# A change to a kernel

A Trainium2 kernel in raw Bass. Each change is traced through the code before it is run; then its result is given, and at the end why.

## The inputs

From the reference program:

~~~python
D_MODEL = 1024
BATCH = 1
SEQ = 512
DEPTH = 2
N_MIXERS = 2
HEAD_DIM = 64
N_HEADS = D_MODEL // HEAD_DIM
N_KV_HEADS = N_HEADS // 4
GROUP = N_HEADS // N_KV_HEADS
Q_DIM = N_HEADS * HEAD_DIM
KV_DIM = N_KV_HEADS * HEAD_DIM
QKV_DIM = Q_DIM + 2 * KV_DIM
WINDOW = 128
BLOCK = 128
ROT_DIM = HEAD_DIM // 4
ROPE_THETA = 500000.0
CONV_CH = D_MODEL
CONV_WIDTH = 31
D_FF = 2816
FFN_RES_WEIGHT = 0.5
NORM_EPS = 1e-6
LN_EPS = 1e-5
N_ATTN_LAYERS = (DEPTH + 1) // 2
N_CONV_LAYERS = DEPTH // 2
kernel_name = "hybrid_swa_sink_conformer_conv_macaron"
_drawn_inputs = setup_inputs
def setup_inputs(seed: int = 0) -> dict:
    key = jax.random.key(seed)
    ks = jax.random.split(key, 20)
    def nrm(k, shape, scale):
        return jax.random.normal(k, shape, jnp.float32) * scale
    na, nc = N_ATTN_LAYERS, N_CONV_LAYERS
    return {
        "x": nrm(ks[0], (BATCH, SEQ, D_MODEL), 1.0),
        "norm_pre": 1.0 + nrm(ks[1], (DEPTH, 3, D_MODEL), 0.05),
        "norm_post": 1.0 + nrm(ks[2], (DEPTH, 3, D_MODEL), 0.05),
        "w_ffn_in": nrm(ks[3], (DEPTH, 2, D_MODEL, 2 * D_FF), D_MODEL ** -0.5),
        "w_ffn_out": nrm(ks[4], (DEPTH, 2, D_FF, D_MODEL), D_FF ** -0.5),
        "attn_w_qkv": nrm(ks[5], (na, D_MODEL, QKV_DIM), D_MODEL ** -0.5),
        "attn_b_qkv": nrm(ks[6], (na, QKV_DIM), 0.02),
        "attn_w_o": nrm(ks[7], (na, Q_DIM, D_MODEL), Q_DIM ** -0.5),
        "attn_b_o": nrm(ks[8], (na, D_MODEL), 0.02),
        "attn_sinks": nrm(ks[9], (na, N_HEADS), 0.5),
        "conv_w_pw1": nrm(ks[10], (nc, D_MODEL, 2 * CONV_CH), D_MODEL ** -0.5),
        "conv_b_pw1": nrm(ks[11], (nc, 2 * CONV_CH), 0.02),
        "conv_w_dw": nrm(ks[12], (nc, CONV_WIDTH, CONV_CH), CONV_WIDTH ** -0.5),
        "conv_b_dw": nrm(ks[13], (nc, CONV_CH), 0.02),
        "conv_ln_g": 1.0 + nrm(ks[14], (nc, CONV_CH), 0.05),
        "conv_ln_b": nrm(ks[15], (nc, CONV_CH), 0.02),
        "conv_w_pw2": nrm(ks[16], (nc, CONV_CH, D_MODEL), CONV_CH ** -0.5),
        "conv_b_pw2": nrm(ks[17], (nc, D_MODEL), 0.02),
    }
def setup_inputs(seed=0):
    import zlib
    import numpy as np
    out = dict(_drawn_inputs(seed))
    spreads = {}
    factors = {'attn_sinks': 3.917, 'conv_b_pw1': 4.851, 'conv_ln_b': 5.182, 'conv_b_pw2': 3.273}
    for name, (base, spread) in spreads.items():
        noise = np.random.default_rng([zlib.crc32(name.encode()), seed]).standard_normal(out[name].shape)
        drawn = base * np.exp(spread * noise) if base else spread * noise
        out[name] = __import__('jax').numpy.asarray(drawn.astype(out[name].dtype))
    for name, factor in factors.items():
        out[name] = (out[name] * factor).astype(out[name].dtype)
    return out
~~~

## The kernel

This version passes the check below. Parts that the changes do not touch are left out, as marked.

~~~python
from contextlib import ExitStack
import numpy as np
import concourse.bass as bass
from concourse import mybir
F32 = mybir.dt.float32
F32R = mybir.dt.float32r
BF16 = mybir.dt.bfloat16
ALU = mybir.AluOpType
ACT = mybir.ActivationFunctionType
AX = mybir.AxisListType
P = 128
D = 1024
T = 512
KD = D // P
# ... lines 15 to 17 left out
HEADS, KV, HD = 16, 4, 64
GROUP = HEADS // KV
ROT, THETA = HD // 4, 500000.0
NB = T // P
CW = 31
RING = 4
BLK = 8
SLOT = BLK * P
EPS, LN_EPS = 1e-6, 1e-5
PH = 4
# ... lines 28 to 33 stand in the diff
NAT = 2
CONVS = KD - NAT
EARLY = 4
SUBS = 6
HALF_WEIGHT = (0, 2, 3, 5)
FFN_SLOTS = 2 * KF + KD * len(FFN_GROUPS)
QKV_SLOTS, DOWN_SLOTS, PW1_SLOTS = 12, KD, 2 * KD
FFN0 = 0
QKV = FFN0 + FFN_SLOTS
# ... lines 43 to 50 left out
for _name, _n in (("pre", SUBS * KD), ("post", SUBS * KD), ("b_qk", 10), ("b_o", KD), ("b_pw1", 2 * KD),
                  ("ln_g", KD), ("ln_b", KD), ("b_pw2", KD),
# ... lines 53 to 55 left out
N_COLS = _at
# ... lines 57 to 59 left out
def build_program(nc, stream, xT, cols_in, rope_c, rope_s, ident_in, ident_b_in, mask_in, mats_in, conv_in,
                  u_dram, z_dram, outT):
    ctx = ExitStack()
    with ctx:
        def sb(name, shape, dt=F32):
            return ctx.enter_context(nc.sbuf_tensor(name, shape, dt))
        def sem(name):
            return ctx.enter_context(nc.semaphore(name))
# ... lines 68 to 74 left out
        G, U = sb("gate_tmp", [P, 2, T]), sb("up_tmp", [P, 2, T])
        ss = sb("sum_sq", [P, T])
        sq = sb("sq_tmp", [P, 2, T])
        r_pre = sb("r_pre", [P, T])
        cols = sb("cols", [P, N_COLS])
        rc, rs = sb("rope_cos", [P, T]), sb("rope_sin", [P, T])
# ... lines 81 to 84 left out
        qT = sb("qT", [P, KD, T])
        kT = sb("kT", [P, 2, T])
# ... lines 87 to 96 left out
        u = [Vf[:, i * T:(i + 1) * T] for i in range(2)]
        al = a_lo[:, :, :].bitcast(F32).rearrange("p a n -> p (a n)")
        ug = al[:, 0:2 * GROUPS * (PAD + NT)].rearrange("p (i g n) -> p i g n", i=2, g=GROUPS)
        conv_c = sb("conv_consts", [P, P + CONVS * GROUPS + NAT * (CW + 1) + P + PH - 1])
        same_q, b_dw = conv_c[:, 0:P], conv_c[:, P:P + CONVS * GROUPS]
        at = P + CONVS * GROUPS
        w_nat = [[conv_c[:, at + c * CW + i:at + c * CW + i + 1] for i in range(CW)] for c in range(NAT)]
        at += NAT * CW
        b_nat = [conv_c[:, at + c:at + c + 1] for c in range(NAT)]
        at += NAT
        phase = [conv_c[:, at + PH - 1 - q:at + PH - 1 - q + P] for q in range(PH)]
# ... lines 108 to 114 stand in the diff
        kf = kT[:, :, :].rearrange("p a n -> p (a n)")
        zg = [z.rearrange("p (g n) -> p g n", g=GROUPS) for z in
              (kf[:, 0:T], kf[:, T:2 * T], rc[:, :], rs[:, :], U[:, 1, :], G[:, 1, :])]
        zsq_sum, *zsq = [z.rearrange("p (g n) -> p g n", g=GROUPS) for z in (G[:, 0, :], U[:, 0, :], ss[:, :])]
        m0, dl, var = sb("mean_early", [P, NT]), sb("mean_rest", [P, NT]), sb("var", [P, NT])
        dl_sq, std = m0, var
        early = sq[:, 0, :].rearrange("p (j n) -> p j n", j=EARLY)
        y = qT
        yv = y[:, :, :].rearrange("p a n -> p (a n)")
        u_nat = [yv[:, NAT * T + c * (CW - 1 + T):NAT * T + (c + 1) * (CW - 1 + T)] for c in range(NAT)]
        nat_acc = [y[:, KD - NAT + c, :] for c in range(NAT)]
# ... lines 126 to 134 stand in the diff
        WO_BANKS = 4, 5
        A_LAST, B_LAST, BCAST_LAST = (6, 7, 0), (1, 2, 3), bank[0]
        OUT_BANKS = 6, 7, 1, 2
        PE_OUT, PE_FULL = len(OUT_BANKS), 2
        gains = [G[:, :, :].rearrange("p a n -> p (a n)")[:, k * P:(k + 1) * P] for k in range(PE_OUT)]
        last_sq = sq[:, 1, :], sq[:, 0, :], U[:, 0, :]
        def keys(n):
            return 2 * P if n else P
# ... lines 143 to 157 left out
        s_evac = sem("slot_evacuated")
# ... lines 159 to 164 left out
        s_bc, s_rpre = sem("rms_broadcast"), sem("r_pre_ready")
# ... lines 166 to 174 left out
        s_mats = [sem(f"tap_matrix_loaded{i}") for i in range(MATS)]
# ... lines 176 to 180 left out
        s_cv, s_zg = sem("group_convolved"), sem("z_groups_ready")
        s_early = sem("early_groups_added")
        s_tap, s_m0bc, s_nat = sem("tap_added"), sem("early_mean_broadcast"), sem("direct_chunk_centred")
        s_nsq, s_nsum = sem("direct_chunk_squared"), sem("direct_chunks_added")
        s_m0mm, s_m0, s_zc = sem("early_mean_summed"), sem("early_mean_ready"), sem("z_centred")
# ... lines 186 to 193 left out
        HALVES = slice(0, T // 2), slice(T // 2, T)
        def col(name, i):
            return cols[:, COLS[name] + i:COLS[name] + i + 1]
        def blk(ring, s, k, width=P):
            return ring[:, s, k * width:(k + 1) * width]
        block = ctx.enter_context(nc.Block())
        @block.sync
        def _(sp):
            PRE = SUBS * KD
            sp.dma_start(cols[:, 0:PRE], cols_in[:, 0:PRE]).then_inc(s_pre, 16)
            for k in range(KD):
                at = slice(k * P, (k + 1) * P)
                sp.dma_start(h[:, k, :], xT[at, :]).then_inc(s_h0[k], 16)
                sp.dma_start(first_raw[:, :, at], stream[0:RING, :, at].rearrange("s p n -> p s n")
                             ).then_inc(s_raw0[k], 16)
                if k == 2:
                    sp.dma_start(cols[:, PRE:], cols_in[:, PRE:]).then_inc(s_cols, 16)
            for s in range(RING):
                sp.dma_start(raw[:, s, :], stream[RING + s, :, :]).then_inc(s_raw[s], 16)
            def load(n, s):
                sp.wait_ge(s_lo, n + (1 - RING))
                sp.dma_start(raw[:, s, :], stream[bass.ds(n, 1), :, :].rearrange("a p n -> p (a n)")
                             ).then_inc(s_raw[s], 16)
            def loads(turn0, turn1):
                with sp.Fori(turn0, turn1) as i:
                    for s in range(RING):
                        load(RING * i + s, s)
# ... lines 221 to 237 stand in the diff
                sp.dma_start(by_groups(z_dram, i), zg[i]).then_inc(s_zd[i % 4], 16)
            def load_y(i):
                sp.wait_ge(s_zd[i % 4], 16 * (i // 4 + 1))
                sp.dma_start(y[:, NAT + i, :], z_dram[i, :, :]).then_inc(s_y[NAT + i], 16)
            conv_turn = (PW1 + 2 * RING) // RING
            loads(2, conv_turn)
            for j in range(KD):
                n = PW1 + 2 * RING + 2 * j
# ... lines 246 to 249 left out
                if j == 0:
                    sp.wait_ge(s_root, 3 * 4 + 1)
                    load_matrices(0)
                if j >= NAT:
                    store_u(j - NAT)
                    load_groups(j - NAT)
            load_matrices(CONVS - 1)
            for i in range(EARLY):
                store_z(i)
            sp.wait_ge(s_nat, NAT)
            for i in range(EARLY):
                load_y(i)
            store_z(4)
            sp.wait_ge(s_sqmm, 1)
# ... lines 264 to 267 left out
            def store(done, first, m, tok):
                sp.wait_ge(done, (SUBS - 1) * KD + m - first + 1)
                sp.dma_start(outT[m * P:(m + 1) * P, tok], h[:, m, tok]).then_inc(s_out, 16)
# ... lines 271 to 274 left out
            sp.wait_ge(s_out, 16 * (KD - PE_FULL + KD - PE_OUT + PE_OUT))
        @block.gpsimd
        def _(pool):
# ... lines 278 to 282 left out
            def swap(c, x):
                half = ROT // 2
                pool.wait_ge(s_qb, c + 1)
                for o in range(0, P, HD):
                    pool.dma_start(swapped[c][o:o + half, :], x[o + half:o + ROT, :]).then_inc(s_swap[c], 16)
                    pool.dma_start(swapped[c][o + half:o + ROT, :], x[o:o + half, :]).then_inc(s_swap[c], 16)
# ... lines 289 to 295 left out
            for i in range(2):
                nc.gpsimd.memset(ug[:, i, :, 0:PAD], 0.0).then_inc(s_zeros, 1)
# ... lines 298 to 301 left out
        def _(pe):
# ... lines 303 to 348 left out
            def four_slots(n0, x, out, hi_ready, lo_ready):
                for k in range(KD - 2):
                    pe.wait_ge(*hi_ready(k))
                    for s in range(RING):
                        if k == 0:
                            pe.wait_ge(s_lo, n0 + s + 1)
                            pe.wait_ge(s_evac, n0 + s - RING + 1)
# ... lines 356 to 366 left out
            def first_four(n0, sub):
# ... lines 368 to 370 left out
                def upper(k, tok):
                    for s in range(RING):
                        if k == 0 and tok == A:
                            pe.wait_ge(s_lo, n0 + s + 1)
                            if s == 0:
                                pe.wait_ge(s_evac0, 2 * sub)
                                pe.wait_ge(s_evac, n0 - RING)
                        for part in range(2):
                            nc.tensor.matmul(bank[FIRST_BANKS[s]][:, tok], w[KD * s + k][part], x_hi[:, k, tok],
                                             start=(k == 0 and tok == A and part == 0), stop=False,
                                             skip_group_check=True)
# ... lines 382 to 384 left out
                for k in range(KD):
# ... lines 386 to 389 left out
                    if k == 4:
                        pe.wait_ge(s_diag, 3 * sub)
                        pe.wait_ge(s_evac, n0)
# ... lines 393 to 429 left out
            def body(n, s):
                pe.wait_ge(s_lo, n + 1)
                pe.wait_ge(s_evac, n + (1 - RING))
# ... lines 433 to 441 left out
            def down_slot(n, s, blocks=KD, ready=None):
                pe.wait_ge(s_lo, n + 1)
                pe.wait_ge(s_evac, n + (1 - RING))
# ... lines 445 to 450 left out
            def last_slot(n, s, blocks=KD):
                pe.wait_ge(s_lo, n + 1)
                pe.wait_ge(s_evac, n + (1 - RING))
# ... lines 454 to 465 left out
            def last_two(n0, sub, blocks=KD):
# ... lines 467 to 473 left out
                pe.wait_ge(s_evac, n0 + 6)
                for i in range(2):
                    s = 2 + i
                    for k in range(blocks):
# ... lines 478 to 483 left out
                        if (i, k) == (1, 0):
                            pe.wait_ge(s_diag, 3 * sub + 2)
                            pe.wait_ge(s_rpre, sub + 1)
# ... lines 487 to 500 left out
            def last_three(n0, blocks):
                A, B = HALVES
                sub = SUBS - 1
                for i in range(3):
                    s = 1 + i
                    pe.wait_ge(s_lo, n0 + 6 + i)
                    if i == 2:
                        pe.wait_ge(s_evac, n0 + 5)
# ... lines 509 to 512 left out
                for i in range(3):
                    s = 1 + i
                    for k in range(blocks):
# ... lines 516 to 523 left out
                        if (i, k) == (1, 1):
                            pe.wait_ge(s_diag, 3 * sub + 2)
                            pe.wait_ge(s_rpre, sub + 1)
                            broadcast(BCAST, range(NB // 2)).then_inc(s_bc, 1)
                    last.then_inc(s_mm, 1)
            def output():
                A, B = HALVES
                sub, done = SUBS - 1, [0, 0]
                def residual(k, tok):
                    nc.tensor.matmul(bank[OUT_BANKS[k]][:, tok], ident[:, :], h[:, k, tok], start=True, stop=False,
                                     skip_group_check=True)
                def gained(k, half):
# ... lines 536 to 539 left out
                    nc.tensor.matmul(bank[OUT_BANKS[k]][:, tok], gains[k], f[:, k, tok], start=False, stop=True,
                                     skip_group_check=True).then_inc(s_sum, 1)
# ... lines 542 to 556 left out
                pe.wait_ge(s_evac, SLOTS)
# ... lines 558 to 574 left out
            def qkv(n0, sub):
# ... lines 576 to 579 left out
                for half in range(2):
                    n, s = n0 + 10 + half, 2 + half
                    pe.wait_ge(s_lo, n + 1)
                    for t in range(NB):
                        if half == 0 and t % 2 == 0:
                            pe.wait_ge(s_evac, n0 + 7 + t // 2)
# ... lines 586 to 597 left out
            def scores(t):
# ... lines 599 to 601 left out
                if t == 0:
                    pe.wait_ge(s_rpre, 2)
                if t == 1:
                    pe.wait_ge(s_evac, QKV + 10)
# ... lines 606 to 618 left out
            def attention():
# ... lines 620 to 628 left out
                def values(t):
# ... lines 630 to 632 left out
                    if t == 0:
                        pe.wait_ge(s_v, 2)
                        pe.wait_ge(s_evac, QKV + QKV_SLOTS)
# ... lines 636 to 666 left out
                        out_product(0, 1)
                    if t == steps - 2:
                        out_product(1, 2)
                    if t == steps - 1:
                        out_product(2, 4)
                values(steps - 1)
                out_product(4, KD)
                for m in range(2, KD - 2):
# ... lines 675 to 694 stand in the diff
                        ins = nc.tensor.matmul(out[:, 0:NT], same_q, src[:, g, :], start=(first and g == 0),
# ... lines 696 to 702 stand in the diff
                                                stop=(j == EARLY - 1))
                    last.then_inc(s_m0mm, 1)
                def sum_rest(j):
                    pe.wait_ge(s_zc, j + 1)
                    sum_groups(BCAST, zg[j], False, j == CONVS - 1).then_inc(s_dlmm, 1)
                def sum_direct(out, src, ready, first):
                    pe.wait_ge(s_nsum, ready)
                    for q in range(PH):
                        ins = nc.tensor.matmul(out[:, 0:NT], phase[q], src[:, q * NT:(q + 1) * NT],
                                               start=(first and q == 0), stop=False)
                    return ins
                def sum_squares(added):
                    if added:
                        pe.wait_ge(s_root, 3 * sub + 1)
                        sum_direct(STAT, nat_sq[0], 2, True)
                        pe.wait_ge(s_zsqadd, CONVS - 2)
                        sum_groups(STAT, zsq_sum, False, False)
                        return
                    pe.wait_ge(s_zsq, CONVS)
                    sum_groups(STAT, zsq[(CONVS - 1) % 2], False, True).then_inc(s_sqmm, 1)
                first_body(n0, sub)
                body(n0 + 6, 2)
                for i in range(EARLY):
                    for n in range(2 * i + 7, 2 * i + 9):
                        body(n0 + n, n % RING)
# ... lines 728 to 744 stand in the diff
                for q in range(PH):
                    ins = nc.tensor.matmul(out[:, q * NT:(q + 1) * NT], ident[:, q:q + 1].broadcast_to([P, P]),
                                           v[:, :], start=True, stop=True)
                return ins
            def layer_norm():
                pe.wait_ge(s_dl, 1)
                spread_phases(bank[6], dl).then_inc(s_lbc, 1)
                keep_warm(6, out=5)
# ... lines 753 to 769 left out
        @block.scalar
        def _(act):
# ... lines 772 to 789 left out
            def keep_r_pre(sub):
                act.wait_ge(s_bc, 3 * sub + 1)
                nc.scalar.activation(r_pre[:, :], BCAST[:, :], ACT.Copy).then_inc(s_rpre, 1)
            def sqrt_table():
                nc.scalar.activation(tiny[:, 0:1], eps[:, 0:1], ACT.Sqrt)
            def pair_steps(n, s, turn, q, chunk, first=False, second=True):
                if not first:
                    next_slot(n, s, turn)
                act.wait_ge(s_evac, n + 1)
# ... lines 799 to 804 left out
            def down(n0, last_of=None):
# ... lines 806 to 812 left out
                for m in range(KD - 3 if final else KD - 2):
# ... lines 814 to 818 left out
                    act.wait_ge(s_evac, n + 1)
# ... lines 820 to 837 left out
            def last_boundary():
# ... lines 839 to 847 left out
                for i in range(3):
                    act.wait_ge(s_evac, SLOTS - 2 + i)
# ... lines 850 to 861 left out
            def boundary(sub, n0):
                root_of(3 * sub + 2, slice(0, NB // 2))
                for k in range(KD):
                    act.wait_ge(s_ha, KD * sub + k + 1)
                    x_part(sub + 1, k, HALVES[0], s_xa)
                    if k == 1:
                        for i in range(2):
                            act.wait_ge(s_evac, n0 - 1 + i)
# ... lines 870 to 901 left out
            def qkv(n0):
                for c in range(QKV_SLOTS):
# ... lines 904 to 906 left out
                    if 1 <= c <= 10:
                        act.wait_ge(s_evac, n)
# ... lines 909 to 916 left out
            def exps(t):
# ... lines 918 to 920 left out
                for b in range(2):
                    for cc in range(2):
                        j = 2 * b + cc
                        nc.scalar.activation(prob[t % 2][:, j, 2 * P - keys(t // 4):],
                                             scored(bank[(4, 0)[t % 2] + b], t // 4)[:, cc, :], ACT.Exp,
                                             bias=neg_m[:, t % 2, j:j + 1], scale=HD ** -0.5,
                                             accum_out=row_sum[:, t % 2, j:j + 1])
                nc.scalar.activation(sink_e[:, t % 2, :], sink_in[:, t % 2, :], ACT.Exp).then_inc(s_exp, 1)
            def attention():
                def copy_blocks(t):
# ... lines 931 to 934 left out
                    nc.scalar.activation(probT[t % 2][:, kb0:, :], pair[:, kb0:, :], ACT.Copy).then_inc(s_tb, 1)
# ... lines 936 to 949 left out
            def conv(n0):
                def square(j):
                    act.wait_ge(s_zc, j + 1)
                    if j >= 3:
                        act.wait_ge(s_zsqadd, j - 2)
                    nc.scalar.activation(zsq[j % 2] if j else zsq_sum, zg[j], ACT.Square).then_inc(s_zsq, 1)
                for j in range(KD):
# ... lines 957 to 960 left out
                    act.wait_ge(s_evac, n + 1)
                    g = G[:, j % 2, :]
                    nc.scalar.activation(g, g, ACT.Sigmoid, bias=col("b_pw1", KD + j)).then_inc(s_sig, 1)
# ... lines 964 to 970 left out
                nc.scalar.activation(std[:, :], var[:, :], ACT.Sqrt, bias=eps[:, 1:2]).then_inc(s_lroot, 1)
                nc.scalar.activation(tiny[:, 1:2], eps[:, 0:1], ACT.Silu)
                for m in range(KD):
                    act.wait_ge(s_z, m + 1)
                    nc.scalar.activation(f[:, m, :].rearrange("p (n q) -> p q n", q=PH),
                                         y[:, m, :].rearrange("p (q n) -> p q n", q=PH), ACT.Silu,
                                         bias=col("ln_b", m), scale=col("ln_g", m)).then_inc(s_zact, 1)
# ... lines 978 to 982 left out
            for k in range(KD):
                at = slice(k * P, (k + 1) * P)
# ... lines 985 to 987 left out
                if k < KD - 1:
                    nc.scalar.activation(w_hi[:, :, at], first_raw[:, :, at], ACT.Copy).then_inc(s_hi0, 1)
                else:
                    for s in range(RING):
                        nc.scalar.activation(w_hi[:, s, at], first_raw[:, s, at], ACT.Copy).then_inc(s_hi, 1)
# ... lines 993 to 1010 left out
        def _(dve):
# ... lines 1012 to 1024 left out
            def invert(count, at=slice(0, NB)):
# ... lines 1026 to 1028 left out
                nc.vector.reciprocal(r_col[:, at], root_col[:, at]).then_inc(s_diag, 1)
# ... lines 1030 to 1034 left out
            def add_h_square(sub, k):
# ... lines 1036 to 1038 left out
                nc.vector.tensor_tensor(f[:, 0, :], f[:, 0, :], f[:, k, :], ALU.add).then_inc(s_hacc, 1)
            def scale_to(dst, out, n, rpre=None):
                dve.wait_ge(s_mm, n + 1)
                if rpre:
                    dve.wait_ge(s_rpre, rpre)
                nc.vector.tensor_tensor(dst, out[:, :], r_pre[:, :], ALU.mult).then_inc(s_evac, 1)
            def pair_steps(n, s, q, chunk, rpre, out, first=False, second=True):
# ... lines 1046 to 1050 left out
                dve.wait_ge(s_evac, n + 2)
# ... lines 1052 to 1064 left out
            def evacuate(n, s, m, how):
                dve.wait_ge(s_mm, n + 1)
                to_f(s, m, how).then_inc(s_evac, 1)
            def add_f_square(sub, m):
# ... lines 1069 to 1071 left out
                nc.vector.tensor_tensor(ss[:, :], ss[:, :], sq[:, m % 2, :], ALU.add).then_inc(s_facc, 1)
# ... lines 1073 to 1077 left out
            def down(n0, how, last_of=None):
# ... lines 1079 to 1093 left out
                if final:
                    add_f_square(sub, 4)
                    for i in range(3):
                        dve.wait_ge(s_mm0, 2 * sub + 1 + i)
                        to_f(A_LAST[i], 5 + i, how, HALVES[0]).then_inc(s_evac0, 1)
                        if i:
                            dve.wait_ge(s_fsq, 10 * sub + 5 + i)
                            dve.wait_ge(s_facc, 7 * sub + 3 + i)
                            nc.vector.tensor_tensor(ss[:, HALVES[0]], ss[:, HALVES[0]], last_sq[i - 1][:, HALVES[0]],
                                                    ALU.add).then_inc(s_facc, 1)
# ... lines 1104 to 1115 left out
            def add_residual(sub, k, tok, done):
                dve.wait_ge(s_dve, chain[0])
                nc.vector.scalar_tensor_tensor(out=h[:, k, tok], in0=f[:, k, tok], scalar=col("post", sub * KD + k),
                                               in1=h[:, k, tok], op0=ALU.mult, op1=ALU.add).then_inc(done, 1)
            def last_boundary():
# ... lines 1121 to 1123 left out
                def last_evacuated(i):
                    dve.wait_ge(s_mm, SLOTS - 2 + i)
                    to_f(B_LAST[i], 5 + i, "add", HALVES[1]).then_inc(s_evac, 1)
# ... lines 1127 to 1147 left out
            def boundary(sub, n0, how):
# ... lines 1149 to 1151 left out
                for k in range(KD):
                    scale_by_rms(k, A, BCAST)
                    add_residual(sub, k, A, s_ha)
                    if k == 1:
                        for i in range(2):
                            dve.wait_ge(s_mm, n0 - 1 + i)
                            to_f(B_BANKS[i], 6 + i, how, B).then_inc(s_evac, 1)
# ... lines 1159 to 1193 left out
            def qkv(n0):
                dve.wait_ge(s_const, CONSTS)
                def rotate(c):
# ... lines 1197 to 1200 left out
                    nc.vector.tensor_tensor(x, U[:, 0, :], U[:, 1, :], ALU.add).then_inc(s_rope, 1)
# ... lines 1202 to 1219 left out
                for t in range(NB):
                    nc.vector.scalar_tensor_tensor(out=V[:, t, :], in0=v_out(t),
                                                   scalar=r_col[:, t:t + 1],
                                                   in1=cols[:, COLS["b_v"]:COLS["b_v"] + 2 * P],
                                                   op0=ALU.mult, op1=ALU.add).then_inc(s_evac if t % 2 else s_v, 1)
# ... lines 1225 to 1240 left out
            def normalise(t):
# ... lines 1242 to 1245 left out
                for j in range(4):
                    at = slice(2 * P - keys(t // 4), 2 * P)
                    ins = nc.vector.tensor_scalar(prob[i][:, j, at], prob[i][:, j, at], den[:, i, j:j + 1], None,
                                                  ALU.mult)
                ins.then_inc(s_p, 1)
            def attention():
                def out_lo(t):
                    n, cp = divmod(t, 4)
                    at = slice(2 * cp, 2 * cp + 2), slice(n * P, (n + 1) * P)
                    dve.wait_ge(s_ohi, t + 1)
                    nc.vector.tensor_tensor(a_lo[:, at[0], at[1]],
                                            bank[2 + t % 2][:, 0:2 * P].rearrange("p (c q) -> p c q", c=2),
                                            a_hi[:, at[0], at[1]].bitcast(F32), ALU.subtract).then_inc(s_o, 1)
# ... lines 1259 to 1268 left out
            def conv(n0):
                def gate(j):
                    dve.wait_ge(s_sig, j + 1)
                    if j < NAT:
                        nc.vector.scalar_tensor_tensor(out=u_nat[j][:, CW - 1:], in0=U[:, j % 2, :],
                                                       scalar=col("b_pw1", j), in1=G[:, j % 2, :],
                                                       op0=ALU.add, op1=ALU.mult).then_inc(s_u, 1)
                        return
                    if j >= NAT + 2:
                        dve.wait_ge(s_ud[j % 2], 16 * ((j - NAT) // 2))
                    nc.vector.scalar_tensor_tensor(out=u[j % 2].rearrange("p (q n) -> p n q", q=PH),
                                                   in0=U[:, j % 2, :].rearrange("p (n q) -> p n q", q=PH),
# ... lines 1281 to 1286 stand in the diff
                                            m0[:, None, :].broadcast_to([P, GROUPS, NT]), ALU.subtract
# ... lines 1288 to 1301 stand in the diff
                                            ALU.subtract).then_inc(s_zc, 1)
                def add_squares(j):
                    dve.wait_ge(s_zsq, j + 1)
                    if j >= 2:
                        dve.wait_ge(s_zsqadd, j - 1)
                    nc.vector.tensor_tensor(zsq_sum, zsq_sum, zsq[j % 2], ALU.add).then_inc(s_zsqadd, 1)
                def taps(k0, count):
                    for k in range(k0, k0 + count):
                        i, c = divmod(k, NAT)
                        if k == 0:
                            dve.wait_ge(s_u, NAT)
                            dve.wait_ge(s_zeros, 4 + NAT)
                        if i == 0:
                            ins = nc.vector.tensor_scalar(nat_acc[c], u_nat[c][:, 0:T], w_nat[c][0], b_nat[c],
                                                          ALU.mult, ALU.add)
                        else:
                            dve.wait_ge(s_tap, k - NAT + 1)
                            ins = nc.vector.scalar_tensor_tensor(out=nat_acc[c], in0=u_nat[c][:, i:i + T],
                                                                 scalar=w_nat[c][i], in1=nat_acc[c],
                                                                 op0=ALU.mult, op1=ALU.add)
                        ins.then_inc(s_tap, 1)
                    return k0 + count
                def direct_centred(c):
                    dve.wait_ge(s_tap, NAT * CW)
                    dve.wait_ge(s_m0bc, 1)
                    nc.vector.tensor_tensor(y[:, c, :].rearrange("p (q n) -> p q n", q=PH),
                                            nat_acc[c].rearrange("p (n q) -> p q n", q=PH),
                                            BCAST.rearrange("p (q n) -> p q n", q=PH), ALU.subtract
                                            ).then_inc(s_nat, 1)
                k = 0
                for j in range(KD):
                    for e in range(2):
# ... lines 1334 to 1345 left out
                        if e == 0 and j >= RING:
                            dve.wait_ge(s_zg, j - RING + 1)
# ... lines 1348 to 1363 left out
                dve.wait_ge(s_nat, NAT)
                nc.vector.tensor_tensor(nat_sum, y[:, 0, :], y[:, 1, :], ALU.add).then_inc(s_nsum, 1)
                bias_less_mean(4)
                dve.wait_ge(s_nsq, NAT)
                nc.vector.tensor_tensor(nat_sq[0], nat_sq[0], nat_sq[1], ALU.add).then_inc(s_nsum, 1)
# ... lines 1369 to 1374 left out
                dve.wait_ge(s_dlmm, 1 + CONVS - EARLY)
                nc.vector.tensor_scalar(dl[:, :], BCAST[:, 0:NT], 1.0 / D, None, ALU.mult).then_inc(s_dl, 1)
# ... lines 1377 to 1405 left out
            for k in range(KD):
                at = slice(k * P, (k + 1) * P)
# ... lines 1408 to 1420 left out
            for sub in HALF_WEIGHT:
                at = cols[:, COLS["post"] + sub * KD:COLS["post"] + (sub + 1) * KD]
# ... lines 1423 to 1443 left out
def down_slots(w):
    k = w.shape[0] // P
    out = np.zeros((KD, P, BLK, P), w.dtype)
    out[:, :, :k] = w.reshape(k, P, KD, P).transpose(2, 1, 0, 3)
    return out.reshape(KD, P, SLOT)
def ffn_slots(w_in, w_out):
    pairs = np.stack([up_slots(w_in[:, :FF]), up_slots(w_in[:, FF:])], 1)
    parts, c = [], 0
    for chunks in FFN_GROUPS:
        parts.append(pairs[c:c + chunks].reshape(2 * chunks, P, SLOT))
        parts.append(down_slots(w_out[c * P:(c + chunks) * P]))
        c += chunks
    return parts
def tables():
    pos = np.arange(T, dtype=np.float32)
    inv = np.float32(THETA) ** (-np.arange(0, ROT, 2, dtype=np.float32) / np.float32(ROT))
    ang = pos[None, :] * inv.astype(np.float32)[:, None]
    rc, rs = np.ones((P, T), np.float32), np.zeros((P, T), np.float32)
    r = ROT // 2
    for o in range(0, P, HD):
        rc[o:o + r] = rc[o + r:o + ROT] = np.cos(ang)
        rs[o:o + r], rs[o + r:o + ROT] = -np.sin(ang), np.sin(ang)
    q, k = np.arange(P)[:, None], np.arange(2 * P)[None, :]
    diff = q + P - k
    band = (diff >= 0) & (diff < P)
    mask = np.repeat(np.where(band, 0.0, -1e30).astype(np.float32)[:, None], 2, 1)
    return rc, rs, np.eye(P, dtype=np.float32), mask
def tap_matrices(w):
    out = np.zeros((KD, GROUPS, GC, PH, SHIFTS, GC, PH), w.dtype)
    c = np.arange(GC)
    w = w.reshape(CW, KD, GROUPS, GC)
    for m in range(SHIFTS):
        for p in range(PH):
            for q in range(PH):
# ... lines 1478 to 1484 stand in the diff
def kernel(x, norm_pre, norm_post, w_ffn_in, w_ffn_out, attn_w_qkv, attn_b_qkv, attn_w_o, attn_b_o, attn_sinks,
           conv_w_pw1, conv_b_pw1, conv_w_dw, conv_b_dw, conv_ln_g, conv_ln_b, conv_w_pw2, conv_b_pw2):
    import concourse.bacc as bacc
    import ml_dtypes
    from concourse.bass_utils import run_bass_kernel_spmd
# ... lines 1490 to 1495 stand in the diff
    qk_cols = np.concatenate([q_dim + np.arange(kv_dim), q_cols])
    w_v = w_qkv[0][:, q_dim + kv_dim:].reshape(2, 4, P, kv_dim).transpose(0, 2, 1, 3).reshape(2, P, SLOT)
    pw1 = np.stack([up_slots(w_pw1[0][:, :D]), up_slots(w_pw1[0][:, D:])], 1).reshape(2 * KD, P, SLOT)
    stream = np.concatenate(
# ... lines 1500 to 1516 stand in the diff
    ins = {"stream": stream, "xT": np.ascontiguousarray(x[0].T), "cols_in": np.ascontiguousarray(col_in),
           "rope_c": rc, "rope_s": rs, "ident_in": ident, "ident_b_in": ident.astype(bf),
           "mask_in": mask.astype(bf), "mats_in": tap_matrices(w_dw.reshape(CW, D))[NAT:],
           "conv_in": np.concatenate([same_q, b_groups[:, NAT * GROUPS:], *direct], 1)}
    nc = bacc.Bacc("TRN2", target_bir_lowering=False, num_devices=1, dynamic_dma_scratch_size=4096)
    args = [nc.dram_tensor(n, a.shape, mybir.dt.from_np(a.dtype), kind="ExternalInput").ap() for n, a in ins.items()]
    out = nc.dram_tensor("outT", (D, T), F32, kind="ExternalOutput").ap()
    scratch = [nc.dram_tensor(n, (KD, P, T), F32).ap() for n in ("u_scratch", "z_scratch")]
    build_program(nc, *args, *scratch, out)
    r = run_bass_kernel_spmd(nc, [ins], core_ids=[0])
    return np.ascontiguousarray(r.results[0]["outT"].T)[None]
~~~

## The check

Each version is built for the chip and then run in the instruction-level simulator with its race detector on. The run must end, and the outputs must be finite and agree with the reference within bounds. A version can fail by a data race, a semaphore race, a deadlock, NaN or inf, wrong values, a read of memory that it has not written, or a refusal by the build. The simulator fills memory that was never written with NaN and refuses most reads of bytes that still belong to an earlier tile.

## Change 1, to the kernel above

~~~diff
--- before.py
+++ after.py
@@ -28,6 +28,8 @@
 NT = T // PH
 GC = P // PH
 GROUPS = P // GC
+HALF = P // 2
+PAIRS = GROUPS // 2
 SHIFTS = (CW - 2 + PH) // PH + 1
 PAD = SHIFTS - 1
 TAPS = SHIFTS * PH
@@ -108,7 +110,7 @@
         extra = sb("tap_matrix", [P, SHIFTS * P])
         spare = extra[:, 0:2 * T]
         swapped = [*(a_lo[:, k, :].bitcast(F32) for k in range(KD)), spare[:, 0:T], spare[:, T:2 * T]]
-        MAT = SHIFTS * P
+        MAT = 2 * SHIFTS * HALF
         extra2 = sb("tap_matrix2", [P, MAT])
         mats = [*(fv[:, i * MAT:(i + 1) * MAT] for i in range(3)), extra[:, :], extra2[:, :]]
         MATS = len(mats)
@@ -126,9 +128,10 @@
         nat_sq, nat_sum = nat_acc, sq[:, 1, :]
         first_raw = qT[:, :, :].rearrange("p a n -> p (a n)").rearrange("p (s n) -> p s n", s=RING)
         warm = U[:, 0, :].bitcast(BF16)
-        bank = [ctx.enter_context(nc.psum_tensor(f"bank{i}", [P, T], F32)) for i in range(6)]
-        pair = ctx.enter_context(nc.psum_tensor("bank67", [P, 2, T], F32))
-        bank += [pair[:, 0, :], pair[:, 1, :]]
+        two_banks = [ctx.enter_context(nc.psum_tensor(f"bank{i}{i + 1}", [P, 2, T], F32)) for i in range(0, 8, 2)]
+        pair = two_banks[3]
+        bank = [two_banks[i // 2][:, i % 2, :] for i in range(8)]
+        conv_out = [two_banks[i] for i in (3, 2, 3, 2, 3, 0)]
         STAT, BCAST, BCAST_B = bank[4], bank[5], bank[0]
         FIRST_BANKS = 6, 7, 2, 3
         A_BANKS, B_BANKS = (6, 7), (0, 1)
@@ -221,17 +224,17 @@
             def by_groups(dram, j):
                 return dram[j, :, :].rearrange("(g c) (q n) -> (c q) g n", g=GROUPS, q=PH)
             def load_matrices(i):
-                for k in range(MATS + GROUPS * (i - 1) if i else 0, min(MATS + GROUPS * i, GROUPS * CONVS)):
+                for k in range(MATS + PAIRS * (i - 1) if i else 0, min(MATS + PAIRS * i, PAIRS * CONVS)):
                     if i:
                         sp.wait_ge(s_cv, k - MATS + 1)
-                    sp.dma_start(mats[k % MATS], mats_in[k // GROUPS, k % GROUPS, :, :]).then_inc(s_mats[k % MATS], 16)
+                    sp.dma_start(mats[k % MATS], mats_in[k // PAIRS, k % PAIRS, :, :]).then_inc(s_mats[k % MATS], 16)
             def store_u(i):
                 sp.wait_ge(s_u, NAT + i + 1)
                 sp.dma_start(u_dram[i, :, :], u[i % 2]).then_inc(s_ud[i % 2], 16)
             def load_groups(i):
                 sp.wait_ge(s_ud[i % 2], 16 * (i // 2 + 1))
                 if i >= 2:
-                    sp.wait_ge(s_cv, GROUPS * (i - 1))
+                    sp.wait_ge(s_cv, PAIRS * (i - 1))
                 sp.dma_start(ug[:, i % 2, :, PAD:], by_groups(u_dram, i)).then_inc(s_ug[i % 2], 16)
             def store_z(i):
                 sp.wait_ge(s_zc, i + 1)
@@ -675,20 +678,28 @@
                     down_slot(WO + m, m % RING)
                 last_two(WO, 1)
             def convolution(n0, sub):
-                def convolve(j, groups=range(GROUPS)):
-                    if 0 in groups:
+                def convolve(j, halves=range(PAIRS)):
+                    if 0 in halves:
                         pe.wait_ge(s_ug[j % 2], 16 * (j // 2 + 1))
                         if j == 0:
                             pe.wait_ge(s_zeros, 4)
+                        if j == 1:
+                            pe.wait_ge(s_rpre, sub + 1)
                         if j >= 2:
-                            pe.wait_ge(s_zg if j - 2 < EARLY else s_zc, j - 1)
-                    for g in groups:
-                        k = GROUPS * j + g
+                            pe.wait_ge(s_zg, j - 1)
+                        if j == CONVS - 1:
+                            pe.wait_ge(s_evac, n0 + 14)
+                    for i in halves:
+                        k = PAIRS * j + i
                         pe.wait_ge(s_mats[k % MATS], 16 * (k // MATS + 1))
                         for m in range(SHIFTS):
-                            last = nc.tensor.matmul(bank[6 + j % 2][:, g * NT:(g + 1) * NT],
-                                                    mats[k % MATS][:, m * P:(m + 1) * P],
-                                                    ug[:, j % 2, g, m:m + NT], start=(m == 0), stop=(m == PAD))
+                            for odd, rows, out in ((0, 0, 0), (0, 1, 1), (1, 0, 1), (1, 1, 0)):
+                                at, to = slice(rows * HALF, (rows + 1) * HALF), slice(out * HALF, (out + 1) * HALF)
+                                block = odd * SHIFTS + m
+                                last = nc.tensor.matmul(conv_out[j][to, odd, i * NT:(i + 1) * NT],
+                                                        mats[k % MATS][at, block * HALF:(block + 1) * HALF],
+                                                        ug[at, j % 2, 2 * i + odd, m:m + NT],
+                                                        start=(m == 0), stop=(m == PAD), skip_group_check=True)
                         last.then_inc(s_cv, 1)
                 def sum_groups(out, src, first, last):
                     for g in range(GROUPS):
@@ -696,7 +707,7 @@
                                                stop=(last and g == GROUPS - 1))
                     return ins
                 def sum_early():
-                    pe.wait_ge(s_rpre, sub + 1)
+                    pe.wait_ge(s_zg, EARLY)
                     for j in range(EARLY):
                         pe.wait_ge(s_early, j + 1)
                         last = nc.tensor.matmul(BCAST[:, 0:NT], same_q, early[:, j, :], start=(j == 0),
@@ -728,17 +739,16 @@
                     convolve(i)
                 body(n0 + 15, 3)
                 sum_early()
-                convolve(4, range(0, 2))
+                convolve(4, range(0, 1))
                 pe.wait_ge(s_m0, 1)
                 spread_phases(BCAST, m0).then_inc(s_m0bc, 1)
-                convolve(4, range(2, 4))
-                convolve(5, range(0, 2))
+                convolve(4, range(1, 2))
+                convolve(5, range(0, 1))
                 pe.wait_ge(s_nat, NAT)
                 sum_direct(BCAST, nat_sum, 1, True).then_inc(s_dlmm, 1)
                 sum_rest(4)
-                convolve(5, range(2, 3))
+                convolve(5, range(1, 2))
                 sum_squares(True)
-                convolve(5, range(3, 4))
                 sum_rest(5)
                 sum_squares(False)
             def spread_phases(out, v):
@@ -1281,6 +1291,10 @@
                                                    scalar=col("b_pw1", j),
                                                    in1=G[:, j % 2, :].rearrange("p (n q) -> p n q", q=PH),
                                                    op0=ALU.add, op1=ALU.mult).then_inc(s_u, 1)
+                def by_pairs(z):
+                    return z.rearrange("p (i odd) n -> p odd i n", odd=2)
+                def convolved(j):
+                    return conv_out[j][:, :, 0:PAIRS * NT].rearrange("p odd (i n) -> p odd i n", i=PAIRS)
                 def bias_less_mean(j):
                     nc.vector.tensor_tensor(zg[j],
                                             b_dw[:, GROUPS * j:GROUPS * (j + 1), None].broadcast_to([P, GROUPS, NT]),
@@ -1288,14 +1302,12 @@
                                             ).then_inc(s_bm, 1)
                 def centred(j):
                     dve.wait_ge(s_bm, j - EARLY + 1)
-                    dve.wait_ge(s_cv, GROUPS * (j + 1))
-                    nc.vector.tensor_tensor(zg[j], bank[6 + j % 2][:, :].rearrange("p (g n) -> p g n", g=GROUPS),
-                                            zg[j], ALU.add).then_inc(s_zc, 1)
+                    dve.wait_ge(s_cv, PAIRS * (j + 1))
+                    nc.vector.tensor_tensor(by_pairs(zg[j]), convolved(j), by_pairs(zg[j]), ALU.add).then_inc(s_zc, 1)
                 def biased(j):
-                    dve.wait_ge(s_cv, GROUPS * (j + 1))
-                    nc.vector.tensor_tensor(zg[j], bank[6 + j % 2][:, :].rearrange("p (g n) -> p g n", g=GROUPS),
-                                            b_dw[:, GROUPS * j:GROUPS * (j + 1), None].broadcast_to([P, GROUPS, NT]),
-                                            ALU.add).then_inc(s_zg, 1)
+                    dve.wait_ge(s_cv, PAIRS * (j + 1))
+                    bias = b_dw[:, GROUPS * j:GROUPS * (j + 1), None].broadcast_to([P, GROUPS, NT])
+                    nc.vector.tensor_tensor(by_pairs(zg[j]), convolved(j), by_pairs(bias), ALU.add).then_inc(s_zg, 1)
                 def centre(j):
                     dve.wait_ge(s_zg, j + 1)
                     nc.vector.tensor_tensor(zg[j], zg[j], m0[:, None, :].broadcast_to([P, GROUPS, NT]),
@@ -1478,7 +1490,13 @@
                 tap = CW - 1 + PH * (m - PAD) + p - q
                 if 0 <= tap < CW:
                     out[:, :, c, p, m, c, q] = w[tap]
-    return out.reshape(KD, GROUPS, P, SHIFTS * P)
+    out = out.reshape(KD, PAIRS, 2, 2, HALF, SHIFTS, 2, HALF)
+    out = np.stack([out[:, :, :, r, :, :, r] for r in range(2)], 2)
+    return out.transpose(0, 1, 2, 4, 3, 5, 6).reshape(KD, PAIRS, P, 2 * SHIFTS * HALF)
+def convolved_order():
+    r = np.arange(D)
+    swapped = (r // P >= NAT) & (r // GC % 2 == 1)
+    return np.where(swapped, r ^ (GC // 2), r)
 def group_tables():
     i = np.arange(P)
     return (i[:, None] % PH == i[None, :] % PH).astype(np.float32)
@@ -1490,6 +1508,7 @@
     given = dict(locals())
     (x, norm_pre, norm_post, w_ffn_in, w_ffn_out, w_qkv, b_qkv, w_o, b_o, sinks, w_pw1, b_pw1, w_dw, b_dw, ln_g, ln_b,
      w_pw2, b_pw2) = (np.asarray(given[n]) for n in kernel.__code__.co_varnames[:kernel.__code__.co_argcount])
+    order = convolved_order()
     heads = [head_of(c // 2, b, c % 2) for c in range(KD) for b in range(2)]
     q_cols = np.concatenate([np.arange(hd * HD, (hd + 1) * HD) for hd in heads])
     q_dim, kv_dim = HEADS * HD, KV * HD
@@ -1500,17 +1519,17 @@
         ffn_slots(w_ffn_in[0, 0], w_ffn_out[0, 0])
         + [up_slots(w_qkv[0][:, qk_cols]), w_v, down_slots(w_o[0][q_cols])]
         + ffn_slots(w_ffn_in[0, 1], w_ffn_out[0, 1]) + ffn_slots(w_ffn_in[1, 0], w_ffn_out[1, 0])
-        + [pw1, down_slots(w_pw2[0])] + ffn_slots(w_ffn_in[1, 1], w_ffn_out[1, 1]))
+        + [pw1, down_slots(w_pw2[0][order])] + ffn_slots(w_ffn_in[1, 1], w_ffn_out[1, 1]))
     def cols(v):
         return v.reshape(-1, P).T
     sink_order = [head_of(cp, b, cc) for cp in range(4) for b in range(2) for cc in range(2)]
     col_in = np.concatenate(
-        [cols(norm_pre), cols(norm_post), cols(b_qkv[0][qk_cols]), cols(b_o), cols(b_pw1), cols(ln_g), cols(ln_b),
+        [cols(norm_pre), cols(norm_post), cols(b_qkv[0][qk_cols]), cols(b_o), cols(b_pw1), cols(ln_g[0][order]), cols(ln_b[0][order]),
          cols(b_pw2),
          np.broadcast_to(sinks[0][sink_order], (P, HEADS)), np.broadcast_to(b_qkv[0][q_dim + kv_dim:], (P, kv_dim))], 1)
     rc, rs, ident, mask = tables()
     same_q = group_tables()
-    b_groups = np.broadcast_to(b_dw.reshape(KD * GROUPS, GC, 1), (KD * GROUPS, GC, PH)).reshape(KD * GROUPS, P).T
+    b_groups = np.broadcast_to(b_dw[0][order].reshape(KD * GROUPS, GC, 1), (KD * GROUPS, GC, PH)).reshape(KD * GROUPS, P).T
     direct = (*(w_dw.reshape(CW, D)[:, c * P:(c + 1) * P].T for c in range(NAT)), cols(b_dw[0])[:, :NAT],
               np.broadcast_to((np.arange(P + PH - 1) % PH == PH - 1).astype(np.float32), (P, P + PH - 1)))
     bf = ml_dtypes.bfloat16
~~~

### Trace

1. The diff in order.
   - Constants HALF=64 and PAIRS=2 are added. MAT becomes 2·SHIFTS·HALF.
   - PSUM becomes four two-bank tensors, with `bank[i]` as views of them. `conv_out` gives the six convolutions banks 67, 45, 67, 45, 67, 01.
   - SP: matrix loads, `s_cv` thresholds and `load_groups` count pairs.
   - PE `convolve`: four 64x64 products per shift, and new waits at j=1 and j=5. `sum_early` waits on `s_zg`, and the tail is reordered.
   - DVE: `by_pairs`/`convolved` views in `centred` and `biased`.
   - Host: `tap_matrices` is repacked. `convolved_order` is applied to `w_pw2`, `ln_g`, `ln_b` and the `b_dw` groups.

2. Sizes. NT=128, GC=32, GROUPS=4, SHIFTS=(31-2+4)//4+1=9. MAT = 2·9·64 = 1152 = 9·128, so no buffer grows. The three slots in `fv` end at 3456. PSUM is still 8 banks in the same order, and `pair` is still banks 6 and 7. `BCAST.rearrange` and `bank[..][:, tok]` now act on views, as banks 6 and 7 already did.

3. Does the host packing agree with the slice PE reads? The old matrix has the same c on rows (c,p) and columns (c,q), so it is zero between the halves c<16 and c>=16. The reshape gives (KD, pair, odd, rowhalf, 64, shift, colhalf, 64). Taking r on both halves and stacking at axis 2 gives (KD, pair, r, odd, 64, shift, 64). The transpose gives (KD, pair, r, 64, odd, shift, 64). Row r·64+h, column (odd·9+m)·64+x is exactly `mats[at, block*HALF...]` with `block = odd * SHIFTS + m`. The local name `block` shadows the outer one only inside `convolve`. The packing agrees.

4. Which channel lands where? For odd=0, rows 0 go to out 0 and rows 1 to out 1. For odd=1 they cross, so partition c·4+q of an odd group holds channel c^16. `convolved_order` applies r^16 where r//32 is odd and r//128>=2. Four groups per chunk keep the parity. Bias groups, `ln_g`, `ln_b` and the rows of `w_pw2` all use `order`, while the direct chunks 0 and 1 stay unpermuted. `same_q` sums by partition mod 4, and 64 is a multiple of 4, so the means are unaffected. The inputs `mats_in` and `ug` stay in the original order. Values hold.

5. Matrix ring. `load_matrices(0)` loads k=0..4, and i=1 loads 5,6 with waits `s_cv`>=1,2. i=2 loads 7,8, i=3 loads 9,10, and i=4 loads k=11 with `s_cv`>=7. i=5 is range(13,12), empty. All 12 are covered if the omitted calls run i=1..4 as the old numbering needs; the lines are left out. Slot 1 reloads for k=11 after pair 6 has incremented to 7, its last reader. PE for k=11 waits 16·3=48 on slot 1, from loads 1, 6 and 11. `load_groups(2)` waits `s_cv`>=2, all of conv 0, and `load_groups(5)` waits 8, all of conv 3. No load waits on a later convolution than before.

6. Do the accumulations damage each other? At i=0, m=0 the four starts hit bank A partitions 0-63, bank A 64-127, bank B 64-127 and bank B 0-63. The Trainium skill's PSUM page says a start clears bits for bank × written quadrants. These four regions are disjoint, so the interleaved m=1..8 each add to their own sum. At i=1 the starts clear bits over i=0's columns, but those sums are complete and the data stays.

7. Can concurrent row tiles collide? The same page reports collisions for two row tiles in one bank × quadrant. Here bank A 0-63 is written only by rows 0-63, and bank B 0-63 only by rows 64-127; this is fixed by `odd`, so i=0 and i=1 agree. AWS's broader sentence forbids different row tiles in one bank at once, and bank A does see both, in different quadrants. The measured condition is not met. The single `then_inc` is on the last product of a pair, and the TensorE page states matmuls complete in program order.

8. Bank reuse, first trips. conv 0 runs after body n0+8, which waited `s_evac`>=n0+5, so slots n0 and n0+1 (FIRST_BANKS 6,7) are evacuated. conv 1 writes STAT and BCAST. `s_rpre`>=sub+1 means ACT finished reading BCAST. That value was broadcast from a reciprocal of the root read out of STAT, so STAT's reader is also done. conv 2 waits `s_zg`>=1 (`biased(0)`), conv 3 waits 2 and conv 4 waits 3: each is the previous reader of the same pair.

9. Last trip: conv 5 writes banks 0 and 1. Slots n0+12 and n0+13 have n%4 of 0 and 1. The body's bank choice is left out, but the ring of four and FIRST_BANKS 6,7,2,3 fit banks 0..3. `s_evac`>=n0+14 covers both slots. Slots 14 and 15 stay in 2 and 3. The pw2 products wait for activations behind `s_dl`, which needs `sum_rest(5)` and so `s_zc`=6, so `centred(5)` has read banks 0 and 1.

10. Does `sum_early` overwrite conv 3 in bank 5? Its new wait `s_zg`>=4 is `biased(3)`, the reader. The removed `s_rpre` wait now precedes it in `convolve(1)`. `sum_squares(True)` writes STAT later still. `spread_phases(bank[6], dl)` follows `centred(4)`, the last reader of 6 and 7.

11. Tail order for a cycle. conv 4 ends at `s_cv`=10, and `centred(4)` waits 10. conv 5's first half makes 11. `sum_rest(4)` needs only `s_zc`=5. The second half gives 12, which `centred(5)` needs. `sum_squares(True)` needs `s_zsqadd`=4, from squares 0..4, and not conv 5. No cycle. The BCAST sum opened by `sum_direct` stays open over conv 5's second half, which touches banks 0 and 1 only.

12. DVE operands. `convolved(j)` is [P,2,2,128] from columns 0:256 of each bank, and all of it is written. `by_pairs` puts group 2i+odd at [odd,i], matching PE. Three free dims fit the three-dimensional patterns that the Trainium skill's DVE operands page names for `s3s3d3_tt`. One input is in PSUM and one in SBUF, which is legal. The output is fp32 in SBUF.

13. PE operands: both inputs start at the same partition, 0 or 64, and the outputs start at 0 or 64. These are legal tile starts under the TensorE page.

14. No fault was found. The riskiest new access is conv 1's and conv 3's use of STAT/BCAST, closed by `pe.wait_ge(s_rpre, sub + 1)` and `pe.wait_ge(s_zg, EARLY)`. Doubt remains for the omitted lines and for the 64x64 fp32 tiles. The forecast is a pass.

Verdict before the run: it passes the check (chance of passing: 82 in 100).

### Result

The version passed the check. It also gave the right result on a Trainium2 chip.

## Why change 1 passed

A near version failed with a data race:

~~~text
PsumBankConflict: PSUM bank conflict (core 0): DVE READ(bank45) and the earlier PE WRITE(bank45) both use PSUM bank 5, partitions 0-31, and nothing orders them: the earlier instruction is PE instruction #6728 and engine DVE is only synchronized with PE instructions through #6701.
Prior Instruction I-5803 :  PE Matmult wait:S[early_groups_added]>=3 out=[dt.float32@bank45_set+512:[[1024, 128], [1, 128]]] in=[dt.float32@sq_tmp_set+256:[[1024, 128], [1, 128]], dt.float32@conv_consts_set:[[347, 128], [1, 128]]] start_tensor_calc=False stop_tensor_calc=False tile_size=(128, 128) tile_position=(0, 0) 
[cut]
~~~

From that version to this one:

~~~diff
--- before.py
+++ after.py
@@ -708,5 +708,5 @@
                     return ins
                 def sum_early():
-                    pe.wait_ge(s_rpre, sub + 1)
+                    pe.wait_ge(s_zg, EARLY)
                     for j in range(EARLY):
                         pe.wait_ge(s_early, j + 1)
~~~

The easiest place to break was bank 5. Before the change the convolutions alternated between banks 6 and 7. Now `conv_out` puts conv 3 in banks 4 and 5, and `biased(3)` reads both through `convolved(j)`. `sum_early` then writes `BCAST[:, 0:NT]`, which is bank 5. `pe.wait_ge(s_zg, EARLY)` holds PE until the fourth `s_zg` increment, which is `biased(3)`.

The near version had `pe.wait_ge(s_rpre, sub + 1)` there, which says nothing about that read. Its message names a DVE read of bank45 against a PE matmul at `bank45_set+512`, waiting `early_groups_added` >= 3 with the start flag False. That is the j = 2 product of `sum_early`. The message does not name the DVE instruction; `biased(3)` is the likely one. Before the change, the convolutions used neither bank 4 nor bank 5, so the old wait was enough.

The rule, from the PSUM page and the message: two engines using one bank and quadrant need an order between them. ACT's read of `BCAST` must also come before conv 1 writes banks 4 and 5, and `convolve` now has the `s_rpre` wait at `j == 1`; no run shown here tests whether that order would hold without it.

The row tiles also hold: `odd` gives each bank half a single row tile, and the chip run gave the right result.

The trace in hindsight. Step 10 decided it: it asked whether `sum_early` overwrites conv 3 in bank 5 and closed that with the `s_zg` >= 4 wait, whose absence produced the near version's race. Recounted: matrix k = 11 waits `s_cv` >= 7 and 16·3 = 48; conv 4 ends at `s_cv` = 10; `centred(5)` needs 12; `s_dlmm` needs 3.

Step 5 rested on left-out `load_matrices` calls, step 9 on the left-out bank choice of `body`, and step 8 partly on left-out readers of STAT. The pass is consistent with all three. The chip's right result settles the doubt about 64x64 fp32 tiles for this kernel. Step 7's reading of the row-tile rule also gave the right result on the chip here.

To carry over. When a change moves results into PSUM banks that other sums already use, list every later writer of those banks and check that its wait covers the new reader, not only the old one.
